# A change to a kernel

A Trainium2 kernel in Tile. Each change is traced through the code before it is run; then its result is given, and at the end why.

## The inputs

From the reference program:

~~~python
D_MODEL = 1024
BATCH = 1
SEQ = 256
DEPTH = 2
GRID_W = 64
CTX_LEN = 256
WIN_H = 8
WIN_W = 16
HD_A = 64
H_A = D_MODEL // 2 // HD_A
H_B = 4
DV_B = D_MODEL // 2 // H_B
DK_B = DV_B // 2
MLSTM_CHUNK = 64
HD_C = 128
H_C = D_MODEL // HD_C
KV_C = max(H_C // 4, 1)
Q_BLOCK = 128
ROPE_THETA = 10000.0
N_EXPERTS = 16
N_GROUPS = 4
EXP_PER_GROUP = N_EXPERTS // N_GROUPS
TOP_K = 2
D_FF_EXPERT = D_MODEL // 2
N_EVEN = (DEPTH + 1) // 2
N_ODD = DEPTH // 2
D_MIX = H_A * HD_A + H_B * DV_B
SIZES_EVEN = (H_A * HD_A, H_A * HD_A, H_A * HD_A,
              H_B * DK_B, H_B * DK_B, H_B * DV_B, H_B * DV_B, 4 * H_B)
D_IN_EVEN = sum(SIZES_EVEN)
SIZES_ODD = (H_C * HD_C, KV_C * HD_C, KV_C * HD_C)
D_IN_ODD = sum(SIZES_ODD)
EPS = 1e-6
NEG_BIG = -1e30
kernel_name = "hybrid_natten_mlstm_gqa_moe_prefix"
_drawn_inputs = setup_inputs
def setup_inputs(seed: int = 0) -> dict:
    key = jax.random.key(seed)
    ks = jax.random.split(key, 32)
    D = D_MODEL
    def nrm(k, shape, scale):
        return jax.random.normal(k, shape, jnp.float32) * scale
    i_b = nrm(ks[13], (N_EVEN, 2, H_B), 0.1)
    f_b = 3.0 + 3.0 * jax.random.uniform(ks[14], (N_EVEN, 2, H_B), jnp.float32)
    mlstm_gate_b = jnp.stack([i_b[:, 0], f_b[:, 0], i_b[:, 1], f_b[:, 1]], axis=1).reshape(N_EVEN, 4 * H_B)
    return {
        "x": nrm(ks[0], (BATCH, SEQ, D), 1.0),
        "c": nrm(ks[1], (BATCH, D), 1.0),
        "ctx": nrm(ks[2], (BATCH, CTX_LEN, D), 1.0),
        "c_ctx": nrm(ks[3], (D,), 1.0),
        "ada_w": nrm(ks[4], (DEPTH, D, 6 * D), 0.5 * D ** -0.5),
        "ada_b": nrm(ks[5], (DEPTH, 6 * D), 0.02),
        "norm_mix_g": 1.0 + nrm(ks[6], (DEPTH, D), 0.05),
        "norm_ffn_g": 1.0 + nrm(ks[7], (DEPTH, D), 0.05),
        "even_w_in": nrm(ks[8], (N_EVEN, D, D_IN_EVEN), D ** -0.5),
        "even_w_out": nrm(ks[9], (N_EVEN, D_MIX, D), D_MIX ** -0.5),
        "na_q_norm_g": 1.0 + nrm(ks[10], (N_EVEN, HD_A), 0.05),
        "na_k_norm_g": 1.0 + nrm(ks[11], (N_EVEN, HD_A), 0.05),
        "na_rpb": nrm(ks[12], (N_EVEN, H_A, 2 * WIN_H - 1, 2 * WIN_W - 1), 0.02),
        "mlstm_gate_b": mlstm_gate_b,
        "mlstm_norm_g": 1.0 + nrm(ks[15], (N_EVEN, H_B * DV_B), 0.05),
        "odd_w_in": nrm(ks[16], (N_ODD, D, D_IN_ODD), D ** -0.5),
        "odd_w_out": nrm(ks[17], (N_ODD, H_C * HD_C, D), (H_C * HD_C) ** -0.5),
        "gqa_q_norm_g": 1.0 + nrm(ks[18], (N_ODD, HD_C), 0.05),
        "gqa_k_norm_g": 1.0 + nrm(ks[19], (N_ODD, HD_C), 0.05),
        "router_w": nrm(ks[20], (D, N_EXPERTS), D ** -0.5),
        "router_b": nrm(ks[21], (N_EXPERTS,), 0.01),
        "exp_w1": nrm(ks[22], (DEPTH, N_EXPERTS, D, D_FF_EXPERT), D ** -0.5),
        "exp_w3": nrm(ks[23], (DEPTH, N_EXPERTS, D, D_FF_EXPERT), D ** -0.5),
        "exp_w2": nrm(ks[24], (DEPTH, N_EXPERTS, D_FF_EXPERT, D), D_FF_EXPERT ** -0.5),
    }
def setup_inputs(seed=0):
    import zlib
    import numpy as np
    out = dict(_drawn_inputs(seed))
    spreads = {}
    factors = {'na_q_norm_g': 8.0,
     'na_k_norm_g': 8.0,
     'na_rpb': 31.159,
     'mlstm_norm_g': 3.077,
     'gqa_q_norm_g': 8.0,
     'gqa_k_norm_g': 8.0}
    for name, (base, spread) in spreads.items():
        noise = np.random.default_rng([zlib.crc32(name.encode()), seed]).standard_normal(out[name].shape)
        drawn = base * np.exp(spread * noise) if base else spread * noise
        out[name] = __import__('jax').numpy.asarray(drawn.astype(out[name].dtype))
    for name, factor in factors.items():
        out[name] = (out[name] * factor).astype(out[name].dtype)
    return out
~~~

## The kernel

This version passes the check below. Parts that the changes do not touch are left out, as marked.

~~~python
import math
from contextlib import ExitStack
import concourse.bass as bass
import concourse.tile as tile
from concourse import mybir
F32 = mybir.dt.float32
F32R = mybir.dt.float32r
I32 = mybir.dt.int32
AF = mybir.ActivationFunctionType
OP = mybir.AluOpType
AX = mybir.AxisListType
PSUM = bass.MemoryType.PSUM
DRAM = bass.MemoryType.DRAM
P = 128
D = 1024
J = D // P
L = 256
S = 256
T = L + S
NB = T // P
# ... lines 21 to 23 left out
NE = 16
F = 512
EPS = 1e-6
NEG = -1e30
CAP, HALF = 128, 64
FAR = -3000.0
SMALL = (("c", (J, 2)), ("ada_b", (2, 6, J)), ("norm_mix", (2, J)), ("norm_ffn", (2, J)), ("na_q", (1,)), ("na_k", (1,)),
         ("mng", (H_B,)), ("gate_b", (1,)), ("rw", (J, 32)), ("rb", (NE,)), ("gqa", (2,)))
SMALLS = sum(math.prod(d) for _, d in SMALL)
CLR = 2
TA = 4
EARLY = [6,0,0,0,5,0,0,0]
BGA = [2]*4
BGM = [[0,1,0,1]]*4
RING3 = 4
# ... lines 39 to 45 stand in the diff
A1C=[2,1]*4
BGP=0
BGQ=0
PRE=2
YS=1
ADP=[0]*8
RINGX=1
PIN=1
# ... lines 54 to 76 left out
def _model(tc, nc, ctx, A, out, dbg):
    V, SC, PE, GP, SY = nc.vector, nc.scalar, nc.tensor, nc.gpsimd, nc.sync
    const = ctx.enter_context(tc.tile_pool(name="const", bufs=1, reuse_waits="tile"))
# ... lines 80 to 82 left out
    PB = {"a": 2, "t": 2, "o": 2, "pj": 1, "ad": 1}
    def pt_(shape, tag, dt=F32):
        return psum.tile(shape, dt, tag=tag, name=tag, bufs=PB[tag])
    def wt_(shape, tag, dt=F32):
        pool = cur["late"] if tag in cur.get("lt", ()) else cur["wk"]
        return pool.tile(shape, dt, tag=tag, name=tag, bufs=cur["wb"].get(tag, 1))
# ... lines 89 to 98 left out
    def slot_pool():
        rings.append(rings.pop(0))
# ... lines 101 to 104 left out
    def wtile(src, a, c, pool=None, t=None):
# ... lines 106 to 108 left out
        pin(SY.dma_start(t, src))
# ... lines 110 to 117 left out
    small, at_ = {}, 0
# ... lines 119 to 124 left out
        small[name] = t
# ... lines 126 to 128 left out
    slots = const.tile([P, P], F32, name="slots")
    GP.iota(slots, pattern=[[1, P]], base=0, channel_multiplier=0, allow_small_or_imprecise_dtypes=True)
    pidx = const.tile([P, 1], F32, name="pidx")
    GP.iota(pidx, pattern=[[0, 1]], base=0, channel_multiplier=1, allow_small_or_imprecise_dtypes=True)
    ident = const.tile([P, P], F32, name="ident")
    V.tensor_scalar(ident, jp, 0.0, None, op0=OP.is_equal)
    ones = const.tile([P, P], F32, name="ones")
# ... lines 136 to 140 left out
    V.tensor_scalar(home, pidx, float(T), None, op0=OP.add)
# ... lines 142 to 145 left out
    V.tensor_scalar(tri, jp, 0.0, None, op0=OP.is_gt)
    maskf = const.tile([P, P], F32, name="maskf")
    V.tensor_scalar(maskf, jp, 0.0, NEG, op0=OP.is_lt, op1=OP.mult)
    maskb = const.tile([P, P], F32, name="maskb")
    V.tensor_scalar(maskb, jp, 0.0, NEG, op0=OP.is_gt, op1=OP.mult)
# ... lines 151 to 156 left out
        x = const.tile(shape, F32, tag="nx%d" % math.prod(shape[1:]), name="nx", bufs=2)
        t = const.tile(shape, F32, tag="nt%d" % math.prod(shape[1:]), name="nt", bufs=2)
        V.tensor_scalar(x, src, mul, EPS, op0=OP.mult, op1=OP.add)
        V.tensor_scalar(dst.bitcast(I32), x.bitcast(I32), -0.5, float(0x5F3759DF), op0=OP.mult, op1=OP.add)
        for _ in range(3):
# ... lines 162 to 179 left out
    def square_sum(quads, j, tag, held=None):
        sq = wt_([P, T], tag)
        SC.activation(sq, XT[:, j, :], AF.Square)
        todo = {j: sq}
        if held is not None:
            held[j] = sq
            todo = dict(held) if len(held) == 4 else {}
# ... lines 187 to 189 left out
    def side_by_side(products):
        first = None
        for out, q, lhsT, rhs, start, stop in reversed(list(products)):
            with tc.issue_after(first.ins) if first else ExitStack():
                done = PE.matmul(out[32 * q:32 * q + 32, :], lhsT=lhsT, rhs=rhs, start=start, stop=stop)
            first = first or done
    def rstd_of(quads):
        n, nb = T, NB
# ... lines 198 to 206 left out
    def ada_tiles(l, g, pool=None):
        src = A["ada_w"][l].rearrange("(j p) c -> p j c", p=P)
        for k in range(J):
            yield wtile(src[:, k:k + 1, g * 2048:(g + 1) * 2048], 1, 2048, pool)
    def ada_group(l, g, tag="ad", tiles=None):
        ps = pt_([P, 512], tag)
# ... lines 213 to 217 left out
        pt = turned(ps, 512, "pj")
        for v in range(2):
            src = pt.rearrange("p jj (v h r) -> p v h jj r", v=2, h=2)[:, v, :, :, 0:2]
# ... lines 221 to 228 left out
    def splitw(w, eng=V):
        a, b = w.shape[1:] if len(w.shape) == 3 else (1, w.shape[1])
        both = []
# ... lines 232 to 260 left out
        PE.matmul(lp, lhsT=ones, rhs=prod, start=True, stop=True)
        V.tensor_reduce(lgb, lp.rearrange("p (m j e) -> p m e j", m=nm, j=J), axis=AX.X, op=OP.add)
        yield brow, lgb
    def moe_front(l, lat0, A2, pool):
        n0 = lat0 * L
        n, nm = T - n0, 2 - lat0
        nb = n // P
# ... lines 268 to 292 left out
        def finish(rt, put_row, brow, lgb):
# ... lines 294 to 307 left out
            R = lambda name, k=NE: rt.tile([P, nb, k], F32, name=name)
# ... lines 309 to 319 left out
            rank, gs, grank = R("rank"), R("gs", 4), R("grank", 4)
            msk, pos, wts = R("msk"), R("pos"), R("wts")
# ... lines 322 to 350 left out
    def extra_blocks(rt, msk, n, cap, tag, more=0):
        nb, nx = n // P, 2 * n // cap
        cn = pt_([P, NE], tag)
        for b in range(nb):
            PE.matmul(cn, lhsT=ones, rhs=msk[:, b, :], start=(b == 0), stop=(b == nb - 1))
        ext, inc, le = (rt.tile([P, NE], F32, name="ext"), rt.tile([P, NE], F32, name="inc"),
                        rt.tile([P, nx, NE], F32, name="le"))
        V.tensor_scalar(ext, cn, float(cap), None, op0=OP.is_gt)
        for k in range(2, n // cap):
            V.scalar_tensor_tensor(ext, cn, float(k * cap), ext, op0=OP.is_gt, op1=OP.add)
        V.tensor_tensor_scan(inc, ones[:, 0:NE], ext, 0.0, op0=OP.mult, op1=OP.add)
        V.tensor_tensor(le, inc[:, None, :].to_broadcast([P, nx, NE]), slots[:, 0:nx, None].to_broadcast([P, nx, NE]),
                        op=OP.is_le)
        lst = rt.tile([P, 3, nx], F32, name="lst")
        V.tensor_reduce(lst[:, 0, :], le, axis=AX.X, op=OP.add)
        V.tensor_tensor(le, le, ext[:, None, :].to_broadcast([P, nx, NE]), op=OP.mult)
        V.tensor_reduce(lst[:, 1, :], le, axis=AX.X, op=OP.add)
        V.tensor_tensor(lst[:, 2, :], slots[:, 0:nx], lst[:, 1, :], op=OP.subtract)
        V.tensor_scalar(lst[:, 2, :], lst[:, 2, :], 1.0, float(cap), op0=OP.add, op1=OP.mult)
        V.tensor_scalar(lst[:, 0, :], lst[:, 0, :], float(NE - 1), None, op0=OP.min)
        ctl = rt.tile([1, nx + 1 + more], I32, name="ctl")
        V.tensor_copy(ctl[:, 0:nx], lst[0:1, 0, :])
        V.tensor_copy(ctl[:, nx:nx + 1], inc[0:1, NE - 1:NE])
        return lst, ctl, nx
# ... lines 375 to 383 left out
        w1, w3, w2 = experts(l)
# ... lines 385 to 392 left out
    def moe_rows(finish, shift, rows, yacc, fst, st, rt, ahead1, tiles, pull):
        yr = None
        n, nb = T, NB
        w1, w3, w2 = experts(0)
        halves = {}
        def put_row(b, i, tp, r, shift):
            if i == 0:
                halves[b] = wt_([P, D], "xg")
            half = halves_of(halves[b], i)
# ... lines 402 to 407 left out
        pos, wts, msk = finish(rt, put_row, *shift)
# ... lines 409 to 442 left out
        def one_hot(pcol, gp=False):
            oh = wt_([P, P], "oh", F32R)
# ... lines 445 to 471 left out
        def x_turn(e):
            XH[e], XL[e] = wt_([P, J, P], "xh", F32R), wt_([P, J, P], "xl", F32R)
            for i in range(2):
                xt = pt_([P, 4, P], "a")
# ... lines 476 to 481 left out
                done = V.tensor_tensor(XL[e][:, s], xt, XH[e][:, s].bitcast(F32), op=OP.subtract)
            return done
        def up(e):
            H13[e] = []
            for _ in range(2):
                h_ = pt_([P, F], "o")
                H13[e].append(h_)
                for kk in range(4):
                    hi, lo = part()
                    for i in range(2):
                        k = 2 * kk + i
                        PE.matmul(h_, lhsT=XH[e][:, k, :], rhs=hi[:, i, :], start=(k == 0), stop=False)
                        PE.matmul(h_, lhsT=XH[e][:, k, :], rhs=lo[:, i, :], start=False, stop=False)
                        PE.matmul(h_, lhsT=XL[e][:, k, :], rhs=hi[:, i, :], start=False, stop=(k == J - 1))
# ... lines 496 to 499 left out
        def a_turn(e):
            at = pt_([P, 4, P], "pj")
            for k in range(4):
                PE.transpose(at[:, k, :], AC[e][:, k * P:(k + 1) * P], ident)
            AH[e], AL[e] = wt_([P, 4, P], "ah", F32R), wt_([P, 4, P], "al", F32R)
            SC.copy(AH[e], at)
            V.tensor_tensor(AL[e], at, AH[e].bitcast(F32), op=OP.subtract)
        def down_(e):
# ... lines 508 to 516 left out
            if e < NE - DIRECT:
                ys = wt_([P, D], "ys")
# ... lines 519 to 536 left out
        lst, ctl, nx = extra_blocks(rt, msk, n, CAP, "t")
        for _ in range(PRE):
            ahead.append(next(source))
        todo = nc.values_load(ctl[0:1, nx:nx + 1], min_val=0, max_val=nx)
        est = ExitStack()
        fb = est.enter_context(tc.tile_pool(name="fb0", bufs=1, reuse_waits="tile"))
        with tc.For_i(0, todo, 1) as it:
            e = nc.values_load(ctl[0:1, bass.ds(it, 1)], min_val=0, max_val=NE - 1)
            off = fb.tile([P, 1], F32, name="off")
            V.tensor_copy(off, lst[:, 2, bass.ds(it, 1)])
            px = fb.tile([P, nb], F32, name="px")
# ... lines 548 to 555 left out
            back = wt_([P, T], "y")
            way_back(ohs, back)
            xs = wt_([P, J, P], "xh")
            for i in range(2):
                xt = pt_([P, 4, P], "a")
# ... lines 561 to 564 left out
            for wsrc in (w1, w3):
                src = wsrc[bass.ds(e, 1)].rearrange("o p j f -> p (o j) f")
# ... lines 567 to 574 left out
            ac = wt_([P, F], "ac")
# ... lines 576 to 582 left out
            src = w2[bass.ds(e, 1)].rearrange("o p j d -> p (o j) d")
# ... lines 584 to 590 left out
            ys = wt_([P, D], "ys")
# ... lines 592 to 605 left out
        for e in range(NE + 1):
            if e < NE:
                up(e)
            if e + 1 < NE:
                x_turn(e + 1)
            if e == NE - 1:
                backs = wt_([P, 2, T], "xg", F32R)
                for d in range(NE - DIRECT, NE):
                    BACK[d] = wt_([P, T], "y", F32R) if d < NE - 2 else backs[:, NE - 1 - d, :]
                    way_back([one_hot(pos[:, b, d:d + 1]) for b in range(nb)], BACK[d])
            if e == NE:
                tiles = iter(list(tiles))
                ahead1(AH1)
                yr = [wslot().rearrange("p (a c) -> p a c", a=2) for _ in range(2)]
# ... lines 620 to 623 left out
            next(dn, None)
            if e < NE:
                gated(e)
            next(dn, None)
            next(dn, None)
            if e < NE:
                a_turn(e)
            next(dn, None)
            next(dn, None)
# ... lines 633 to 635 left out
        def put_back(j, es, first, last):
            for e in es:
                for y in Y[e]:
                    PE.matmul(acc[j], lhsT=y[:, j * P:(j + 1) * P], rhs=BACK[e], start=first, stop=last and y is Y[e][1],
                              skip_group_check=True)
                    first = False
        def sums(j):
            for b in range(nb):
                PE.matmul(acc[j][:, b * P:(b + 1) * P], lhsT=yr[b // 2][:, b % 2, j * P:(j + 1) * P], rhs=ident,
                          start=False, stop=b == nb - 1, skip_group_check=True)
        quads, held = pt_([P, T], "ad"), {}
        tags = ("a", "a", "o", "o", "pj", "t", "t", "a")
        for j0, j1 in ((0, 6), (6, 8)):
            for j in range(j0, j1):
                acc[j] = pt_([P, T], tags[j])
                put_back(j, range(NE - DIRECT, NE - 1), True, False)
            for j in range(j0, j1):
                put_back(j, (NE - 1,), False, False)
# ... lines 654 to 658 left out
    def moe_chip(finish, shift, fst, rt, rowp):
        n, nb = S, S // P
        w1, w3, w2 = experts(1)
        r_hi = rowp.tile([P, nb, D], F32R, name="r_hi")
        r_lo = rowp.tile([P, nb, D], F32R, name="r_lo")
        def put_row(b, i, tp, r, shift):
            t = wt_([P, F], "ac").rearrange("p (k q) -> p k q", k=J)
            hi, lo = halves_of(r_hi[:, b], i), halves_of(r_lo[:, b], i)
            V.scalar_tensor_tensor(t, tp, r, shift, op0=OP.mult, op1=OP.add)
            SC.copy(hi, t)
            GP.tensor_tensor(lo, t, hi.bitcast(F32), op=OP.subtract)
        pos, wts, msk = finish(rt, put_row, *shift)
        fst.close()
        fb = fst.enter_context(tc.tile_pool(name="fb1", bufs=1, reuse_waits="tile"))
        if RING4:
            ring4 = fst.enter_context(tc.tile_pool(name="ring4", bufs=RING4, reuse_waits="tile"))
            rings.extend([ring4] * RING4)
# ... lines 676 to 700 stand in the diff
                        for r in (r_hi, r_lo):
                            PE.matmul(xt[:, jj], lhsT=r[:, b, j * P:(j + 1) * P], rhs=oh[:, b],
                                      start=(b == 0 and r is r_hi), stop=(b == nb - 1 and r is r_lo))
                SC.copy(x[:, nj * q:nj * q + nj], xt)
                yield
        def up(hs, xs, load):
            for half in range(2):
                ws = [load(), load()]
                for h, x in zip(hs, xs):
                    for i in range(4):
                        k = 4 * half + i
# ... lines 712 to 717 stand in the diff
            a = ac[64:128].rearrange("p (k q) -> p k q", k=4)
            SC.activation(a, chunks(h[0:64]), AF.Silu)
            V.tensor_tensor(a, a, chunks(h[64:128]), op=OP.mult)
            return ac
        def a_turn(ac):
            at = pt_([P, 4, HALF], "ad")
            for k in range(4):
                PE.transpose(at[:, k, :], ac[64:128, k * P:(k + 1) * P], ident[64:128, 64:128])
            a = wt_([P, 4, HALF], "at")
            SC.copy(a, at)
            return a
        def row_of(w, i):
            return w[i][:, 0, :] if isinstance(w, list) else w[:, i, :]
        def down_pair(both, load, shared):
            y = [pt_([P, 512], "o") for _ in range(2)]
            ws = {(q, i): load() for q in range(2) for i in range(2 - shared)}
            for q, c in [(q, c) for c in range(2) for q in range(2)]:
                ws.setdefault((q, 1), ws[q, 0])
                for k in (2 * q, 2 * q + 1):
# ... lines 737 to 742 stand in the diff
            for q in range(2):
                w = load()
                for k in (2 * q, 2 * q + 1):
                    for c in range(2):
                        PE.matmul(y[64 * c:64 * c + 64, :], lhsT=a[:, k, :], rhs=w[:, k % 2, c * 512:(c + 1) * 512],
                                  start=(k == 0), stop=(k == 3))
            return y
        def weighted(ys, we):
            yh, yl = (wt_([P, D], t, F32R) for t in ("yh", "yl"))
            for c, y in enumerate(ys):
                s = slice(c * 512, (c + 1) * 512)
                SC.activation(yh[:, s], y, AF.Copy, scale=we)
                V.scalar_tensor_tensor(yl[:, s], y, we, yh[:, s].bitcast(F32), op0=OP.mult, op1=OP.subtract)
            return yh, yl
        def put_back(yh, yl, backs, last):
            for j in range(J):
                for y in (yh, yl):
                    if len(backs) == 1:
                        l, back = y[:, j * P:(j + 1) * P], backs[0]
                    else:
                        l, back = y[:, j % 4 * P:(j % 4 + 1) * P], backs[j // 4]
                    PE.matmul(acc[j // 2][:, j % 2, :], lhsT=l, rhs=back, start=False, stop=last and y is yl,
                              skip_group_check=True)
# ... lines 766 to 786 stand in the diff
        early.extend(wtile(*src) if i not in (XS, YT) else None for i, src in enumerate(srcs))
        if XS < 12:
# ... lines 789 to 862 stand in the diff
                px = fb.tile([P, nb, 1], F32, name="px")
                V.tensor_copy(px, pos[:, :, bass.ds(e, 1)])
# ... lines 865 to 880 stand in the diff
                V.tensor_copy(we, wp[:, S:S + 1])
                back = wt_([P, 2, S], "back")
                for c in range(2):
                    V.tensor_scalar(back[:, c, :], wp[:, 0:S], pslot[:, 1 + c:2 + c], None, op0=OP.is_equal)
                s1, s3, s2 = (w[bass.ds(e, 1)].rearrange("o p j f -> p (o j) f") for w in (w1, w3, w2))
                ex = [w[bass.ds(e, 1)].rearrange("o p j f -> p (o j) f") for w in (w1, w3, w2)]
                srcs = [(w[:, 4 * q:4 * q + 4, :], 4, F) for q in range(2) for w in ex[0:2]]
# ... lines 888 to 894 stand in the diff
                for j in range(J):
                    o = pt_([P, S], "a")
                    PE.matmul(o, lhsT=ys[:, j % 4 * P:(j % 4 + 1) * P], rhs=back[:, j // 4, :], start=True, stop=True)
# ... lines 898 to 925 stand in the diff
        for c in range(2):
            w, y = load(), pt_([P, 256], "o")
            for k in range(4):
                for i in range(2):
                    PE.matmul(y[64 * i:64 * i + 64, :], lhsT=ats[0][:, k, :], rhs=w[:, k, 256 * i:256 * i + 256],
                              start=(k == 0), stop=(k == 3))
            s = slice(256 * c, 256 * c + 256)
            SC.activation(yh[:, s], y, AF.Copy, scale=we)
            V.scalar_tensor_tensor(yl[:, s], y, we, yh[:, s].bitcast(F32), op0=OP.mult, op1=OP.subtract)
# ... lines 935 to 945 left out
    zp = m0.enter_context(tc.tile_pool(name="zp", bufs=1, reuse_waits="tile"))
    qz = [zp.tile([P, 2, T], F32, tag="qz", name="qz", bufs=5) for _ in range(4)]
    oa_hi, oa_lo = {}, {}
    mqz = [zp.tile([P, T], F32, tag="mqz", name="mqz", bufs=H_B) for _ in range(H_B)]
    mo = [zp.tile([P, T], F32, tag="mo", name="mo", bufs=H_B) for _ in range(H_B)]
    wk = m0.enter_context(tc.tile_pool(name="wk", bufs=2, reuse_waits="tile"))
    cur.update(wk=wk, wb={"hi": 2, "lo": 2, "y": 3, "p": 3, "mx": 4, "sm": 4, "rd": 4, "rn": 2})
    rstd = token_rstd()
    for _ in ada_group(0, 0):
        pass
    qsel = const.tile([P, 2], F32, name="qsel")
    V.tensor_scalar(qsel, hsel[:, 0:2], small["na_q"], HD_A ** -0.5, op0=OP.mult, op1=OP.mult)
    msel = const.tile([P, 2], F32, name="msel")
    V.tensor_scalar(msel, hsel[:, 0:2], DK_B ** -0.5, None, op0=OP.mult)
    mng, gbias = small["mng"], small["gate_b"]
    A1, B1 = affine(0, 0, "mix")
    mst = ExitStack()
    mp = mst.enter_context(tc.tile_pool(name="mp", bufs=1, reuse_waits="tile"))
    mk = mp.tile([P, 2, T], F32, name="mk")
    mv = mp.tile([P, NB, H_B, DV_B + 1], F32, name="mv")
    cols = mp.tile([P, 3, NB, 64], F32, name="cols")
# ... lines 967 to 975 left out
    for j in range(J):
        if j == 1:
            parts.append(splitw(w[:, :, P:256]))
        y = wt_([P, T], "y")
        for m, eng in enumerate((V, GP)):
# ... lines 981 to 984 left out
        V.tensor_tensor(h_lo[j], y, h_hi[j].bitcast(F32), op=OP.subtract)
# ... lines 986 to 992 left out
    def mm3(ps, hi, lo, xhi, xlo, first, last, flip=False):
        f = (lambda a, b, **k: PE.matmul(ps, lhsT=b, rhs=a, **k)) if flip else (lambda a, b, **k: PE.matmul(ps, lhsT=a, rhs=b, **k))
        f(hi, xhi, start=first, stop=False)
        f(lo, xhi, start=False, stop=False)
        f(hi, xlo, start=False, stop=last)
    first = [pt_([P, T], t) for t in ("pj", "o")]
    for k in range(J):
        for ps, (hi, lo) in zip(first, parts):
# ... lines 1001 to 1003 left out
        ps = pt_([P, T], tag)
# ... lines 1005 to 1008 left out
        ps = [pt_([P, 512], t) for t in ("pj", "o", "a", "o")]
# ... lines 1010 to 1027 left out
        for _ in range(n):
# ... lines 1029 to 1049 left out
        side_by_side((quads, m, hsel, sq, True, True) for m, sq in enumerate(sqs))
# ... lines 1051 to 1063 left out
    def attention(pr):
        nb_ = ap.tile([P, 2, 6, 64], F32, tag="nab", name="nab", bufs=2)
        SY.dma_start(nb_, A["nabias"][:, 2 * pr:2 * pr + 2])
        for lat in range(2):
# ... lines 1068 to 1097 left out
            if not lat:
                both = zp.tile([P, 2, T], F32R, tag="qz", name="oa", bufs=5)
# ... lines 1100 to 1109 left out
    def gates():
# ... lines 1111 to 1115 left out
        for r in range(2):
            src = wg.rearrange("p j (r fi x) -> p j r fi x", r=2, fi=2)[:, :, r]
# ... lines 1118 to 1120 left out
        ps = pt_([P, T], "pj")
        for k in range(J):
            mm3(ps, ghi[:, k, :], glo[:, k, :], h_hi[k], h_lo[k], k == 0, k == J - 1)
        V.tensor_scalar(gz, ps, gbias, None, op0=OP.add)
# ... lines 1125 to 1129 left out
        V.tensor_scalar(b_, a_, 1.0, None, op0=OP.add)
        V.tensor_scalar(c_, b_, -1.0, None, op0=OP.add)
        V.tensor_tensor(c_, a_, c_, op=OP.subtract)
        SC.activation(a_, b_, AF.Ln)
        V.reciprocal(b_, b_)
        V.tensor_tensor(c_, c_, b_, op=OP.mult)
        V.tensor_tensor(a_, a_, c_, op=OP.add)
# ... lines 1137 to 1146 left out
        V.tensor_tensor_scan(fc, one, lf, 0.0, op0=OP.mult, op1=OP.add)
# ... lines 1148 to 1181 left out
        V.tensor_scalar(jp, ones, dep, 0.0, op0=OP.mult, op1=OP.mult)
# ... lines 1183 to 1188 left out
    for pr in range(4):
# ... lines 1190 to 1193 left out
        for _ in range(2):
            next(filler, None)
            bg(BGA[pr])
    for _ in filler:
# ... lines 1198 to 1216 left out
        pr = h // 2
# ... lines 1218 to 1274 left out
        V.tensor_tensor(t, tp, mo[h], op=OP.mult)
# ... lines 1276 to 1278 left out
        V.tensor_tensor(om_lo[h], t, om_hi[h].bitcast(F32), op=OP.subtract)
# ... lines 1280 to 1326 left out
    for j, _ in enumerate(parts_[6]):
# ... lines 1328 to 1331 left out
        for _ in range(EARLY[j]):
# ... lines 1333 to 1335 left out
    rt = st.enter_context(tc.tile_pool(name="rt0", bufs=1, reuse_waits="tile"))
    wk = st.enter_context(tc.tile_pool(name="ew0", bufs=2, reuse_waits="tile"))
    cur.update(wk=wk, wb={"y": 1, "xg": 4, "xh": XHB, "xl": XHB, "ys": YSB, "hi": HLB, "lo": HLB, "oh": 4, "ah": 2, "al": 2, "ac": ACB, "idx": 6, "we": 6},
               lt=("ys", "ah", "al", "ac", "oh", "idx", "we"))
# ... lines 1340 to 1352 left out
    wk = m1.enter_context(tc.tile_pool(name="wk1", bufs=2, reuse_waits="tile"))
    cur.update(wk=wk, lt=(), wb={"hi": 2, "lo": 2, "x": XB, "y": 2, "sq": SQB, "p": PBUF, "mx": 4, "sm": 4, "pT": 2})
# ... lines 1355 to 1386 left out
        ps = pt_([P, n], tag)
# ... lines 1388 to 1391 left out
        V.tensor_scalar(dst, ps, g, None, op0=OP.mult)
# ... lines 1393 to 1398 left out
        PE.matmul(rp, lhsT=rot, rhs=d, start=True, stop=True)
# ... lines 1400 to 1402 left out
        V.tensor_tensor(d, d, t, op=OP.add)
    def heads(todo, tags, other=iter(())):
# ... lines 1405 to 1413 left out
        back = None
        for i, h in enumerate(todo):
# ... lines 1416 to 1422 left out
            back = sq, dst, t0, at_[h]
# ... lines 1424 to 1435 left out
        ps = [pt_([P, 256], t) for t in ("pj", "o", "ad", "o")]
        for half in range(2):
# ... lines 1438 to 1445 left out
    def attend(h):
        kv = h // (H_C // KV_C)
        pT = wt_([P, NB, S], "pT")
        for b in range(2):
# ... lines 1450 to 1460 left out
            for c in range(NB):
                PE.transpose(tp[:, c, :], p[:, c * P:(c + 1) * P], ident)
            (SC.copy if b else V.tensor_copy)(pT[:, :, b * P:(b + 1) * P], tp)
        o = pt_([P, S], "o")
        for c in range(NB):
            PE.matmul(o, lhsT=v1[:, c, kv * P:(kv + 1) * P], rhs=pT[:, c, :], start=(c == 0), stop=(c == NB - 1))
        o_hi[h] = c1.tile([P, S], F32R, tag="q1", name="o_hi", bufs=H_C)
        SC.copy(o_hi[h], o)
        V.tensor_tensor(o_lo[:, h, :], o, o_hi[h].bitcast(F32), op=OP.subtract)
    w_out1 = A["odd_w_out"][0].rearrange("(j p) c -> p j c", p=P)
    def out_half1(k0):
        for c in range(2):
            w = wtile(w_out1[:, k0:k0 + 4, c * 512:(c + 1) * 512], 4, 512)
            for m in range(4):
                hi, lo = splitw(w[:, :, m * P:(m + 1) * P])
                ps = pt_([P, S], ("pj", "o")[m % 2] if k0 else "pj")
# ... lines 1477 to 1479 left out
                yield
    ada = ada_group(1, 1, A1T, ada_tiles(1, 1, ring2))
    other = normed(0)
    front = heads((0, 1, 2, 3, 8, 9), ("t", "pj"), other)
    next(front)
    rstd = rstd_of(quads)
    for _ in normed(1):
        pass
    for i, _ in enumerate(front):
        bg(A1A[i])
    for m in range(KV_C):
        bc = pt_([P, T], "t")
        spread(bc, lambda b: rk1[:, m, b:b + 1].to_broadcast([P, P]), NB)
        V.tensor_tensor(k1[:, m, :], k1[:, m, :], bc, op=OP.mult)
    values()
    qs = heads((4, 5, 6, 7), ("pj",))
    next(qs)
    for h in range(4):
        attend(h)
        next(qs)
        bg(A1B[h])
    for _ in qs:
# ... lines 1502 to 1507 left out
    for h in range(4, H_C):
        attend(h)
        for i in range(2):
            next(filler)
# ... lines 1512 to 1515 left out
    A2, B2 = affine(1, 3, "ffn")
    *_, shift = moe_shift(1, 1, frp, "pj", B2)
    step, finish = moe_front(1, 1, A2, frp)
    with tc.issue_after(last_exp["q"].ins):
        SC.activation(nothing, ones[:, 0:1], AF.Sigmoid)
    for j, _ in enumerate(out_half1(4)):
        step(j)
    m1.close()
# ... lines 1524 to 1534 stand in the diff
    zero = wt_([P, P], "row")
    GP.memset(zero, 0.0)
    moe_chip(finish, shift, fst, rt, wk)
    fst.close()
    st.close()
def layout(inputs):
    import numpy as np
    a = {k: np.asarray(v) for k, v in inputs.items()}
# ... lines 1543 to 1545 left out
    r["xT"] = np.ascontiguousarray(np.concatenate([a["ctx"][0], a["x"][0]], axis=0).T)
# ... lines 1547 to 1551 left out
    r["smalls"] = np.ascontiguousarray(np.concatenate([
        np.stack([rows(a["c_ctx"]), rows(a["c"][0])], axis=2).reshape(P, -1),
# ... lines 1554 to 1556 left out
        np.broadcast_to(a["router_b"], (P, NE)), a["gqa_q_norm_g"][0][:, None], a["gqa_k_norm_g"][0][:, None]], axis=1))
# ... lines 1558 to 1561 left out
    rpb = np.concatenate([a["na_rpb"][0], np.full((H_A, 15, 1), NEG, np.float32)], axis=2)
# ... lines 1563 to 1569 left out
    t = np.arange(S)
    ang = np.concatenate([(t // 64).astype(f32)[:, None] * inv, (t % 64).astype(f32)[:, None] * inv], axis=1)
    r["rope"] = np.ascontiguousarray(np.stack([np.repeat(np.cos(ang).T, 2, axis=0), np.repeat(np.sin(ang).T, 2, axis=0)], axis=1))
# ... lines 1573 to 1577 left out
def kernel(**inputs):
# ... lines 1579 to 1581 left out
    from concourse import mybir as _mybir
    from concourse.bass_utils import run_bass_kernel_spmd as _run
# ... lines 1584 to 1588 left out
    out = nc.dram_tensor("out_0_dram", (D, S), F32, kind="ExternalOutput").ap()
# ... lines 1590 to 1593 left out
~~~

## The check

Each version is built for the chip and then run in the instruction-level simulator with its race detector on. The run must end, and the outputs must be finite and agree with the reference within bounds. A version can fail by a data race, a semaphore race, a deadlock, NaN or inf, wrong values, a read of memory that it has not written, or a refusal by the build. The simulator fills memory that was never written with NaN and refuses most reads of bytes that still belong to an earlier tile. Tile gives a tile its slot at its first write; tiles of one tag take their slots in the order in which the code first writes them, while other ready work may be reordered; a deadlock over slots is found when the kernel is built.

## Change 1, to the kernel above

~~~diff
--- before.py
+++ after.py
@@ -39,7 +39,6 @@
 DIRECT = 2
 LOOPAT=1
 LOOK1=4
-SHP=12
 A1T='a'
 A1A=[2,2,2,2,1,0]
 A1B=[0]*4
@@ -676,25 +675,27 @@
         acc = [pt_([P, 2, S], t) for t in ("a", "a", "t", "t")]
         for t in acc:
             PE.matmul(t, lhsT=zero, rhs=zero[:, None, :].to_broadcast([P, 4, P]), start=True, stop=False, skip_group_check=True)
-        LAST = NE - 1
-        SHARED = SHP
-        XTRA = SHARED + 1
-        PAIRS = [(2 * i, 2 * i + 1) for i in range(8)] + [(NE,)]
+        QUART = HALF // 2
+        FIX, MED = 2, 5
+        DYN = NE - FIX
+        SMALL0 = FIX + 2 + MED - 1
+        LANES = SMALL0 + DYN - 1 - MED + 1
+        LAST = LANES - 1
+        GROUPS = [(2 * i, 2 * i + 1) for i in range(LAST // 2)] + [(LAST,)]
         OH, X = {}, {}
-        def expert_of(p):
-            return 0 if p in (SHARED, XTRA) else LAST - p if p < SHARED else NE + 1 - p
-        def pick(ps, cols):
-            oh = wt_([P, nb, 4, HALF], "oh", F32R)[:, :, 0:len(ps)]
-            V.tensor_tensor(oh, slots[:, None, None, 0:HALF].to_broadcast([P, nb, len(ps), HALF]),
-                            cols.to_broadcast([P, nb, len(ps), HALF]), op=OP.is_equal)
-            x = wt_([P, J, 4, HALF], "x")[:, :, 0:len(ps)]
+        def pick(ps, cols, width=HALF):
+            m = len(ps)
+            oh = wt_([P, nb, 4 * HALF], "oh", F32R)[:, :, 0:m * width].rearrange("p b (l r) -> p b l r", r=width)
+            V.tensor_tensor(oh, slots[:, None, None, 0:width].to_broadcast([P, nb, m, width]),
+                            cols.to_broadcast([P, nb, m, width]), op=OP.is_equal)
+            x = wt_([P, J, 4 * HALF], "x")[:, :, 0:m * width]
             for i, p in enumerate(ps):
-                OH[p], X[p] = (oh, i), x[:, :, i, :]
-            yield from picked(oh, x, len(ps))
-        def picked(oh, x, ne):
-            nj = 8 // ne
+                OH[p], X[p] = (oh, i), x[:, :, i * width:(i + 1) * width]
+            yield from picked(oh.rearrange("p b l r -> p b (l r)"), x, m * width)
+        def picked(oh, x, cols):
+            nj = 1 << (512 // cols).bit_length() - 1
             for q in range(J // nj):
-                xt = pt_([P, nj, ne, HALF], "pj")
+                xt = pt_([P, nj, cols], "pj")
                 for jj in range(nj):
                     j = nj * q + jj
                     for b in range(nb):
@@ -712,6 +713,13 @@
                         for c in range(2):
                             PE.matmul(h[64 * c:64 * c + 64, :], lhsT=x[:, k, :], rhs=ws[c][:, i, :],
                                       start=(k == 0), stop=(k == J - 1))
+        def up_small(h, xs, load):
+            for half in range(2):
+                ws = [[load(), load()] for _ in xs]
+                for i in range(4):
+                    k = 4 * half + i
+                    side_by_side((h, 2 * c + e, xs[e][:, k, :], ws[e][c][:, i, :], k == 0, k == J - 1)
+                                 for e in range(2) for c in range(2))
         def gated(h):
             ac = wt_([P, F], "ac")
             chunks = lambda t: t.rearrange("p (q k) -> p k q", k=4)
@@ -737,6 +745,14 @@
                     for i, a in enumerate(both):
                         PE.matmul(y[c][64 * i:64 * i + 64, :], lhsT=a[:, k, :], rhs=row_of(ws[q, i], k % 2)[:, c * 512:(c + 1) * 512],
                                   start=(k == 0), stop=(k == 3))
+            return y
+        def down_small(a, load):
+            y = pt_([P, 512], "o")
+            for q in range(2):
+                ws = [load() for _ in range(2)]
+                for k in (2 * q, 2 * q + 1):
+                    side_by_side((y, 2 * c + e, a[:, k, QUART * e:QUART * (e + 1)], ws[e][:, k % 2, c * 512:(c + 1) * 512],
+                                  k == 0, k == 3) for e in range(2) for c in range(2))
             return y
         def down_one(a, load):
             y = pt_([P, 512], "o")
@@ -766,21 +782,20 @@
         def pass_tiles():
             ex = {}
             def of(w, p):
-                if p < 4:
-                    return w[expert_of(p)]
-                return w[bass.ds(ex[p], 1)].rearrange("o p j f -> p (o j) f")
-            for es in PAIRS:
-                es = [e for e in es if e != XTRA]
+                return w[p] if p < FIX else w[bass.ds(ex[p], 1)].rearrange("o p j f -> p (o j) f")
+            for es in GROUPS:
+                es = [e for e in es if e != FIX + 1]
                 for e in es:
-                    if e > 3:
-                        c = nx + 1 + expert_of(e)
-                        ex[e] = nc.values_load(ctl[0:1, c:c + 1], engines=[mybir.EngineType.SP], min_val=0, max_val=LAST)
-                    for q in range(2):
-                        for w in (w1, w3):
-                            yield of(w, e)[:, 4 * q:4 * q + 4, :], 4, F
+                    if e >= FIX:
+                        c = nx + 1 + e
+                        ex[e] = nc.values_load(ctl[0:1, c:c + 1], engines=[mybir.EngineType.SP], min_val=0, max_val=NE - 1)
+                small = SMALL0 <= es[0] < LAST
+                for e, q in [(e, q) for q in range(2) for e in es] if small else [(e, q) for e in es for q in range(2)]:
+                    for w in (w1, w3):
+                        yield of(w, e)[:, 4 * q:4 * q + 4, :], 4, F
                 for q in range(2):
                     for e in es:
-                        yield (of(w2, e)[:, 2 * q:2 * q + 2, :], 2, D) if e < NE else (of(w2, e)[:, :, q * 512:(q + 1) * 512], 4, 512)
+                        yield (of(w2, e)[:, 2 * q:2 * q + 2, :], 2, D) if e < LAST else (of(w2, e)[:, :, q * 512:(q + 1) * 512], 4, 512)
         tiles, early = pass_tiles(), []
         load = lambda: early.pop(0) if early else wtile(*next(tiles))
         srcs = [next(tiles) for _ in range(12)]
@@ -789,74 +804,112 @@
             early[XS] = wtile(*srcs[XS], t=wt_([P, 2048], "x"))
         if YT < 12:
             early[YT] = [wtile(srcs[YT][0][:, i:i + 1], 1, D, t=wt_([P, D], t)) for i, t in enumerate(("yh", "yl"))]
-        first = pick(range(4), pos[:, :, 12:16][:, :, ::-1, None])
+        first = pick(range(FIX), pos[:, :, 0:FIX, None])
         for _ in first:
             pass
-        lst, ctl, nx = extra_blocks(rt, msk, n, HALF, "ad", NE + 1)
         R = lambda name, *k: rt.tile([P, *k], F32, name=name)
-        taken, xe, fl = R("taken", 1), R("xe", 1), R("fl", NE + 1)
-        own, other = R("own", NE), R("other", NE)
-        V.tensor_scalar(taken, lst[:, 0, 0:1], LAST - 3.5, None, op0=OP.is_lt)
-        V.tensor_tensor(xe, lst[:, 0, 0:1], taken, op=OP.mult)
-        V.tensor_scalar(own, slots[:, 0:NE], xe, None, op0=OP.is_equal)
-        V.tensor_scalar(other, slots[:, 0:NE], xe, None, op0=OP.not_equal)
-        V.tensor_tensor(fl[:, 0:NE], slots[:, 0:NE], other, op=OP.mult)
-        V.tensor_copy(fl[:, 0:1], xe)
-        V.tensor_copy(fl[:, NE:], taken)
-        V.tensor_copy(ctl[:, nx + 1:], fl[0:1, :])
-        off, pw, pt = R("offx", 1), R("pw", 2, nb, 32), R("pwt", 2, nb, NE)
-        V.scalar_tensor_tensor(off, taken, 1e6, lst[:, 2, 0:1], op0=OP.mult, op1=OP.add)
+        cn = pt_([P, NE], "ad")
+        for b in range(nb):
+            PE.matmul(cn, lhsT=ones, rhs=msk[:, b, :], start=(b == 0), stop=(b == nb - 1))
+        key, rank = R("key", DYN), R("rankx", DYN)
+        sq_ = [P, DYN, DYN]
+        both = wt_([P, F], "ac")[:, 0:2 * DYN * DYN].rearrange("p (t r e) -> p t r e", t=2, r=DYN)
+        ahead_, perm = both[:, 0], both[:, 1]
+        V.scalar_tensor_tensor(key, cn[:, FIX:], float(NE), slots[:, 0:DYN], op0=OP.mult, op1=OP.subtract)
+        V.tensor_tensor(ahead_, key[:, None, :].to_broadcast(sq_), key[:, :, None].to_broadcast(sq_), op=OP.is_gt)
+        V.tensor_reduce(rank, ahead_, axis=AX.X, op=OP.add)
+        V.tensor_tensor(perm, rank[:, None, :].to_broadcast(sq_), slots[:, 0:DYN, None].to_broadcast(sq_), op=OP.is_equal)
+        nx = 16
+        ctl = rt.tile([1, nx + 1 + LANES], I32, name="ctl")
+        who, byrank = ahead_, R("byrank", DYN)
+        V.tensor_tensor(who, perm, slots[:, None, FIX:NE].to_broadcast(sq_), op=OP.mult)
+        V.tensor_reduce(byrank, who, axis=AX.X, op=OP.add)
+        def lanes_of(put):
+            put(FIX, 0, 1)
+            put(FIX + 2, 1, MED - 1)
+            put(SMALL0, MED + 1, DYN - 1 - MED)
+            put(LAST, MED, 1)
+        lanes_of(lambda l, r, m: V.tensor_copy(ctl[:, nx + 1 + l:][:, 0:m], byrank[0:1, r:r + m]))
+        pw, pr = R("pw", 2, nb, 32), R("pwr", 2, nb, DYN)
+        y = wt_([P, T], "y")
+        pt = y[:, 0:nb * DYN * DYN].rearrange("p (b r e) -> p b r e", b=nb, r=DYN)
         V.memset(pw, FAR)
         for t, src in enumerate((pos, wts)):
-            V.tensor_tensor(pt[:, t], src, own[:, None, :].to_broadcast([P, nb, NE]), op=OP.mult)
-        V.tensor_reduce(pw[:, :, :, SHARED], pt, axis=AX.X, op=OP.add)
-        V.tensor_copy(pw[:, 1, :, XTRA], pw[:, 1, :, SHARED])
-        V.tensor_scalar(pw[:, 0, :, XTRA], pw[:, 0, :, SHARED], off, 1e6, op0=OP.subtract, op1=OP.add)
-        for t, src in enumerate((pos, wts)):
-            V.tensor_tensor(pt[:, t], src, other[:, None, :].to_broadcast([P, nb, NE]), op=OP.mult)
-            for p0, p1 in ((0, SHARED), (XTRA + 1, NE + 1)):
-                e0, e1 = expert_of(p1 - 1), expert_of(p0) + 1
-                swap = pw[:, t, :, p0:p1]
-                V.tensor_tensor(swap, src[:, :, 0:1].to_broadcast([P, nb, p1 - p0]),
-                                own[:, None, e0:e1][:, :, ::-1].to_broadcast([P, nb, p1 - p0]), op=OP.mult)
-                V.tensor_tensor(swap, swap, pt[:, t, :, e0:e1][:, :, ::-1], op=OP.add)
+            for b in range(nb):
+                V.tensor_tensor(pt[:, b], perm, src[:, b, None, FIX:].to_broadcast(sq_), op=OP.mult)
+            V.tensor_reduce(pr[:, t], pt, axis=AX.X, op=OP.add)
+            V.tensor_copy(pw[:, t, :, 0:FIX], src[:, :, 0:FIX])
+        lanes_of(lambda l, r, m: V.tensor_copy(pw[:, :, :, l:l + m].rearrange("p t b l -> p (t b) l"),
+                                               pr[:, :, :, r:r + m].rearrange("p t b l -> p (t b) l")))
+        V.tensor_copy(pw[:, 1, :, FIX + 1], pw[:, 1, :, FIX])
+        V.tensor_scalar(pw[:, 0, :, FIX + 1], pw[:, 0, :, FIX], float(HALF), None, op0=OP.subtract)
         V.tensor_scalar(pw[:, 0], pw[:, 0], 1e3, None, op0=OP.min)
         pp = pt_([32, S], "ad")
         for b in range(nb):
             PE.transpose(pp[:, b * P:(b + 1) * P], pw[:, 0, b, :], ident)
         SC.copy(posT[0:32], pp)
+        cap, over, ext, inc = R("cap", NE), R("over", NE), R("ext", NE), R("inc", NE)
+        V.memset(cap, float(HALF))
+        V.tensor_scalar(over[:, FIX:], rank, float(MED), float(QUART), op0=OP.is_le, op1=OP.mult)
+        V.tensor_scalar(cap[:, FIX:], rank, 0.0, float(HALF), op0=OP.is_equal, op1=OP.mult)
+        V.scalar_tensor_tensor(cap[:, FIX:], over[:, FIX:], float(QUART), cap[:, FIX:], op0=OP.add, op1=OP.add)
+        V.tensor_tensor(over, cn, cap, op=OP.subtract)
+        V.tensor_scalar(ext, over, 0.0, None, op0=OP.is_gt)
+        for k in range(1, n // HALF):
+            V.scalar_tensor_tensor(ext, over, float(k * HALF), ext, op0=OP.is_gt, op1=OP.add)
+        V.tensor_tensor_scan(inc, ones[:, 0:NE], ext, 0.0, op0=OP.mult, op1=OP.add)
+        le, lst = y[:, 0:nx * NE].rearrange("p (x e) -> p x e", e=NE), R("lst", 3, nx)
+        sq_ = [P, nx, NE]
+        V.tensor_tensor(le, inc[:, None, :].to_broadcast(sq_), slots[:, 0:nx, None].to_broadcast(sq_), op=OP.is_le)
+        V.tensor_reduce(lst[:, 0, :], le, axis=AX.X, op=OP.add)
+        V.tensor_tensor(le, le, ext[:, None, :].to_broadcast(sq_), op=OP.mult)
+        V.tensor_reduce(lst[:, 1, :], le, axis=AX.X, op=OP.add)
+        V.tensor_tensor(lst[:, 2, :], slots[:, 0:nx], lst[:, 1, :], op=OP.subtract)
+        V.tensor_tensor(le, slots[:, None, 0:NE].to_broadcast(sq_), lst[:, 0, :, None].to_broadcast(sq_), op=OP.is_equal)
+        V.tensor_tensor(le, le, cap[:, None, :].to_broadcast(sq_), op=OP.mult)
+        V.tensor_reduce(lst[:, 1, :], le, axis=AX.X, op=OP.add)
+        V.scalar_tensor_tensor(lst[:, 2, :], lst[:, 2, :], float(HALF), lst[:, 1, :], op0=OP.mult, op1=OP.add)
+        V.tensor_scalar(lst[:, 0, :], lst[:, 0, :], float(NE - 1), None, op0=OP.min)
+        V.tensor_copy(ctl[:, 0:nx], lst[0:1, 0, :])
+        V.tensor_copy(ctl[:, nx:nx + 1], inc[0:1, NE - 1:NE])
         def way(es):
             m = len(es)
+            small = SMALL0 <= es[0] < LAST
             wp = pt_([P, S + 1], "ad")
-            for c in range(2):
+            w = QUART if small else HALF
+            for c in range(P // w):
                 e = es[c % m]
                 oh, i = OH[e]
                 for b in range(nb):
-                    PE.matmul(wp[64 * c:64 * c + 64, S:], lhsT=oh[:, b, i].bitcast(F32), rhs=pw[:, 1, b, e:e + 1],
+                    PE.matmul(wp[w * c:w * c + w, S:], lhsT=oh[:, b, i].bitcast(F32), rhs=pw[:, 1, b, e:e + 1],
                               start=(b == 0), stop=(b == nb - 1))
             row = wt_([P, P], "row", F32R)
-            V.tensor_copy(row.rearrange("p (m r) -> p m r", m=m), ident[:, es[0]:es[0] + m, None].to_broadcast([P, m, P // m]))
+            r = P // w // m
+            V.tensor_copy(row.rearrange("p (r m w) -> p r m w", r=r, m=m),
+                          ident[:, None, es[0]:es[0] + m, None].to_broadcast([P, r, m, w]))
             PE.matmul(wp[:, 0:S], lhsT=row, rhs=posT, start=True, stop=True)
             we = wt_([P, 1], "we")
             V.tensor_copy(we, wp[:, S:])
             back = wt_([P, 2, S], "back", F32R)
             backs = []
-            for c in range(2 // m):
-                V.tensor_scalar(back[:, c, :], wp[:, 0:S], pslot[:, (0 if m == 2 else 1 + c):][:, 0:1], None, op0=OP.is_equal)
+            for c in range(r):
+                V.tensor_scalar(back[:, c, :], wp[:, 0:S], pslot[:, (3 if small else 1 if m == 1 else 0) + c:][:, 0:1], None, op0=OP.is_equal)
                 backs.append(back[:, c, :])
             return we, backs
         def columns(ps):
             return pw[:, 0, :, ps[0]:ps[-1] + 1][:, :, :, None]
         def later():
-            for ps in (range(4, 8), range(8, 12), range(12, 16), range(16, 17)):
+            for ps in (range(2, 6), range(6, SMALL0)):
                 yield from pick(ps, columns(ps))
+            small = range(SMALL0, LAST)
+            yield from pick(small, columns(small), QUART)
+            yield from pick((LAST,), columns((LAST,)))
         dst = out.rearrange("(j p) t -> p j t", p=P)
         def residual1(j, ps):
             V.scalar_tensor_tensor(XT[:, j, L:], ps, mod[1][:, 5, j, 1:2], XT[:, j, L:], op0=OP.mult, op1=OP.add)
         def further():
             todo = nc.values_load(ctl[0:1, nx:nx + 1], min_val=0, max_val=nx)
-            start = nc.values_load(ctl[0:1, nx + 1 + NE:], min_val=0, max_val=1)
-            with tc.For_i(start, todo, 1) as it:
+            with tc.For_i(0, todo, 1) as it:
                 e = nc.values_load(ctl[0:1, bass.ds(it, 1)], min_val=0, max_val=NE - 1)
                 off = fb.tile([P, 1], F32, name="off")
                 V.tensor_copy(off, lst[:, 2, bass.ds(it, 1)])
@@ -865,16 +918,15 @@
                 V.tensor_scalar(px, px, off, None, op0=OP.subtract)
                 wx = fb.tile([P, nb, 1], F32, name="wx")
                 V.tensor_copy(wx, wts[:, :, bass.ds(e, 1)])
-                oh = fb.tile([P, nb, 1, HALF], F32R, name="ohf")
-                x = wt_([P, J, 1, HALF], "y")
-                V.tensor_tensor(oh, slots[:, None, None, 0:HALF].to_broadcast([P, nb, 1, HALF]),
-                                px[:, :, :, None].to_broadcast([P, nb, 1, HALF]), op=OP.is_equal)
-                for _ in picked(oh, x, 1):
+                oh = fb.tile([P, nb, HALF], F32R, name="ohf")
+                x = wt_([P, J, HALF], "y")
+                V.tensor_tensor(oh, slots[:, None, 0:HALF].to_broadcast([P, nb, HALF]), px.to_broadcast([P, nb, HALF]), op=OP.is_equal)
+                for _ in picked(oh, x, HALF):
                     pass
                 wp = pt_([P, S + 2], "ad")
                 for b in range(nb):
                     for c in range(2):
-                        PE.matmul(wp[64 * c:64 * c + 64, S:S + 1], lhsT=oh[:, b, 0].bitcast(F32), rhs=wx[:, b, :],
+                        PE.matmul(wp[64 * c:64 * c + 64, S:S + 1], lhsT=oh[:, b].bitcast(F32), rhs=wx[:, b, :],
                                   start=(b == 0), stop=(b == nb - 1))
                 spread(wp, lambda b: px[:, b, :].to_broadcast([P, P]), nb)
                 we = fb.tile([P, 1], F32, name="wef")
@@ -888,7 +940,7 @@
                 srcs += [(ex[2][:, 2 * q:2 * q + 2, :], 2, D) for q in range(2)]
                 load = lambda: wtile(*srcs.pop(0))
                 h = pt_([P, F], "o")
-                up([h], [x[:, :, 0, :]], load)
+                up([h], [x], load)
                 y = down_one(a_turn(gated(h)), load)
                 ys = wt_([P, F], "ac")
                 SC.activation(ys, y, AF.Copy, scale=we)
@@ -898,28 +950,31 @@
                     residual1(j, o)
                 SY.dma_start(dst, XT[:, :, L:])
         picks, prev = later(), None
-        for n_, es in enumerate(PAIRS):
-            shared = XTRA in es
+        for es in GROUPS:
+            shared, small = FIX in es, SMALL0 <= es[0] < LAST
             acs = []
             if shared:
                 hs = [pt_([P, F], "o") for _ in es]
                 up(hs, [X[e] for e in es], load)
                 acs = [gated(h) for h in hs]
+                put_back(*prev, False)
             else:
-                for e in es:
+                for e in es[0:1] if small else es:
                     h = pt_([P, F], "o")
-                    up([h], [X[e]], load)
+                    if small:
+                        up_small(h, [X[e] for e in es], load)
+                    else:
+                        up([h], [X[e]], load)
                     acs.append(gated(h))
                     if prev and e == es[0]:
                         put_back(*prev, False)
-            if shared:
-                put_back(*prev, False)
             we, backs = way(es)
             ats = [a_turn(acs[0])]
             next(picks, None)
             if len(es) == 2:
-                ats.append(a_turn(acs[1]))
-                ys = down_pair(ats, load, shared)
+                if not small:
+                    ats.append(a_turn(acs[1]))
+                ys = [down_small(ats[0], load)] if small else down_pair(ats, load, shared)
                 next(picks, None)
                 prev = (*weighted(ys, we), backs)
         yh, yl = (wt_([P, F], t, F32R) for t in ("yh", "yl"))
@@ -1524,11 +1579,13 @@
     st = ExitStack()
     rt = st.enter_context(tc.tile_pool(name="rt1", bufs=1, reuse_waits="tile"))
     wk = st.enter_context(tc.tile_pool(name="ew1", bufs=1, reuse_waits="tile"))
-    pslot = wk.tile([P, 3], F32, name="pslot")
+    pslot = wk.tile([P, 5], F32, name="pslot")
     V.memset(pslot, FAR)
     for q in range(2):
         for c in (0, 1 + q):
             V.tensor_scalar(pslot[64 * q:64 * q + 64, c:c + 1], pidx[64 * q:64 * q + 64], -64.0 * q, None, op0=OP.add)
+    for q in range(4):
+        V.tensor_scalar(pslot[32 * q:32 * q + 32, 3 + q // 2:4 + q // 2], pidx[32 * q:32 * q + 32], -32.0 * q, None, op0=OP.add)
     posT = wk.tile([P, S], F32R, name="posT")
     GP.memset(posT.bitcast(F32), 0.0)
     cur.update(wk=wk, wb={"y": 1, "oh": 2, "x": 2, "ac": 2, "at": 3, "back": 2, "we": 2})
~~~

### Trace

1. The diff, hunk by hunk.
   - `SHP=12` is removed.
   - Lane constants: `PAIRS` and `expert_of` give way to `QUART`, `FIX`, `MED`, `DYN`, `SMALL0`, `LANES`, `LAST` and `GROUPS`. `pick` and `picked` take a width and a column count (tags "oh", "x", PSUM "pj").
   - New `up_small` and `down_small` use PSUM tag "o", four 32-partition quadrants each.
   - `pass_tiles` gets a new order of weight tiles and new `ctl` indices.
   - The first pick now covers `range(FIX)`. The ranking, `ctl`, `pw`, `cap`, `ext` and `lst` are computed inline (PSUM "ad", SBUF "ac", "y", pool rt). `way` and `later` handle 32-row lanes.
   - `further` starts its loop at 0 and has new shapes for `oh` and `x`.
   - The group loop runs over `GROUPS` and has a small branch.
   - `pslot` grows from 3 to 5 columns.

2. Constants. `DYN` = 14, `SMALL0` = 2+2+5-1 = 8, `LANES` = 8+14-1-5+1 = 17, `LAST` = 16. `GROUPS` is (0,1), (2,3), ..., (14,15), (16,). Lanes 0 and 1 are experts 0 and 1. Lanes 2 and 3 share rank 0. Lanes 4 to 7 are ranks 1 to 4, lanes 8 to 15 are ranks 6 to 13, and lane 16 is rank 5. `lanes_of` puts (2,0,1), (4,1,4), (8,6,8) and (16,5,1), and all 14 ranks are placed.

3. Ranking. `key` = 16*count - index, so keys are distinct. `ahead_[r,e]` is key[e] > key[r], its sum over e is the rank, and `perm[r,e]` is rank[e] == r. `who` overwrites `ahead_` after the reduce has read it. "ac" holds 512 floats and 392 are used. In "y", 2*196 = 392 and later 16*16 = 256 of 512 are used. `cap` comes to 128 for rank 0, 64 for ranks 1 to 5 and 32 beyond. The largest overflow, 224, gives four blocks, which the tests against 0, 64, 128 and 192 count. These indices hold.

4. Does `cn` deadlock with `pp`? Both use "ad", which has one buffer, and `V.tensor_tensor(over, cn, cap, op=OP.subtract)` is written after the transposes into `pp`. The release of `cn` waits for that subtract. The subtract needs `cn`, `cap` and `rank`, and none of them comes from `pp` or `posT`. Ready Vector work may be placed before the blocked transposes, so no cycle follows.

5. Shapes in `picked`. `nj = 1 << (512 // cols).bit_length() - 1` parses as a shift by bit_length minus one. For cols = 256 this gives nj = 2 and four trips of q. For cols = 128, nj = 4 and two trips. For cols = 64, nj = 8 and one trip. Each `xt` is 512 fp32, one PSUM bank, the most one matmul output may take by the Trainium skill's PSUM page. The `yield` stands inside the q loop after `SC.copy(x[:, nj * q:nj * q + nj], xt)`, so one `next` writes exactly nj of the eight chunks.

6. Is each x complete before its `up` reads it? The first pick covers lanes 0 and 1 and is drained by `for _ in first: pass`, so group (0,1) reads written data. `later()` then starts with `range(2, 6)`: m = 4, width 64, cols 256, hence four yields of two chunks.

7. The loop by hand. Group (0,1) is not shared and not small. After `ats = [a_turn(acs[0])]` comes the first `next(picks, None)`: `OH[2..5]` and `X[2..5]` are set and chunks 0 and 1 are written. After `down_pair` comes the second: chunks 2 and 3 are written. Nothing else in the trip advances `picks`; `load`, `way`, `weighted` and `put_back` do not touch it.

8. Group (2,3): `shared = FIX in es` is true, so `up(hs, [X[e] for e in es], load)` runs before any further `next`. In `up`, `k = 4 * half + i` runs 0 to 7 with `lhsT=x[:, k, :]`. Half 0 reads chunks 0 to 3, which are written. Half 1 reads chunks 4 to 7 of the same tile, and the code has not yet issued their `SC.copy`. Those copies come from the third and fourth `next`, later in this trip.

9. Could the scheduler cure this by moving the copies earlier? Dependencies follow the order in which the code traces accesses. The matmul reading chunk 4 precedes the copy that writes it, so the copy is a write after a read and must wait for it. The read finds no writer in this tile on any schedule.

10. Does anything else write those bytes under this tile? `x` is a fresh `wt_([P, J, 4 * HALF], "x")`, and its only writer is `picked`. Tag "x" has two buffers, used before by the first pick and, when `XS < 12`, by a weight tile. The slot therefore holds either another tile's data or never-written bytes. The value of `XS` is left out and changes only what the slot holds.

11. Compare with the old count. The first pick then covered four lanes, two groups, so four `next` calls matched the four yields of the following pick. Now the first pick serves one group while the following pick still needs four calls.

12. The pattern recurs. Group (2,3) finishes pick 2..5 with calls 3 and 4. Group (4,5), with calls 5 and 6, finishes lanes 6 and 7. Group (6,7), with calls 7 and 8, writes only chunks 0 to 3 of the small pick. Group (8,9) then enters `up_small` with k up to 7 and again reads unwritten chunks 4 to 7. Calls 9 and 10 finish it, and call 11 writes lane 16 in time.

13. Weight order. For small groups `pass_tiles` yields q, then e, then (w1, w3). `up_small` loads `[[load(), load()] for _ in xs]` per half, which matches. `down_small` loads e0, e1 per q, which also matches. The first twelve tiles are exactly group (0,1) with static experts, so no `ctl` is read before it is written.

14. Small-lane layout. `side_by_side` writes quadrant 2c+e. `gated` uses h[0:64] for w1 and h[64:128] for w3, each with both experts. `down_small` puts column half c, expert e on quadrant 2c+e. `pslot` column 3+q//2 holds pidx-32q on quadrant q, and `row` is ordered (r m w) with r = 2. With two `backs`, `put_back` takes `j % 4` columns and `backs[j // 4]`. All of this agrees. Each quadrant's group has its own `start`, and the skill's PSUM page states that groups in different quadrants of one bank are independent.

15. Legality of new operands. `over` takes one PSUM input, as the Vector engine allows. No GpSimd instruction touches PSUM in the new lines. Partition starts are multiples of 32. The added rt tiles are small and the pool total cannot be formed.

16. Weighing. The certain fault, on every schedule, is the second half of `up` in group (2,3), which reads chunks 4 to 7 of X before their copies. The same fault follows in group (8,9). No build refusal or deadlock was found ahead of it. The forecast is a failure by a read of memory not written in this tile.

Verdict before the run: it reads memory that it has not written, or goes out of bounds (chance of passing: 4 in 100).

### Result

The version read memory that it had not written, or went out of bounds.

~~~text
RuntimeError: Attempt to read data for sbuf tensor x_8586 (id: 1571) accessed memory that's potentially conflicting with
  - x_8412 (line 87, 
~~~

## Trying a fix

Step 8 found this fault: x_8586 is likely the tile of lanes 2 to 5, read too early by `up` in group (2,3), and x_8412 an earlier tag "x" tile from line 87, step 10's slot neighbour. The message is cut there. Two extra advances cure step 12's recurrence too.

~~~diff
--- before.py
+++ after.py
@@ -976,5 +976,6 @@
                     ats.append(a_turn(acs[1]))
                 ys = [down_small(ats[0], load)] if small else down_pair(ats, load, shared)
-                next(picks, None)
+                for _ in range(1 if prev else 3):
+                    next(picks, None)
                 prev = (*weighted(ys, we), backs)
         yh, yl = (wt_([P, F], t, F32R) for t in ("yh", "yl"))
~~~

The yields are 4, 2, 4 and 1. Group (0,1) now makes four calls and later pairs two each, so the totals 4, 6, 8, 10 and 12 complete every pick before its `up`. Each new "x" or "oh" tile still begins after the last written use of the tile two before it. No tile is added. The extra copies follow `down_pair`, so a weight tile in "x" is already used. A hidden fault in the small lanes remains the main risk. Chance of passing: 80 in 100.

The patched version passed the check.

The run confirms the count: with four calls in group (0,1), every pick is complete before its `up` in the simulator; the patched version was not run on a chip. The patch cures the fault and keeps the whole change. It gives up the placing of two advances, which now stand before `weighted` in that group. "Each new "x" or "oh" tile still begins after the last written use" rests on `XS`, which is left out: the first `next` precedes `down_pair`.

## Why change 1 failed

The deciding rule is the checker's rule on bytes of an earlier tile, together with the code's order: a read takes only what earlier lines wrote to that tile, and a copy traced after the read must wait for it. Before the change, the first pick's two groups left four calls ahead of the next tile's first reader, and that protected these lines.

A chip would be harmed: the matmuls precede the copies and use stale bytes of an earlier tile, activations or weights, for half of the contraction (not run).

The trace in hindsight. Steps 5 to 8 decided it: four yields against two calls before `up`. Step 12 rightly carried the same count to group (8,9), where the small pick has only two of four yields. The patched version removes that too: lanes 6 and 7 are already finished in group (2,3), so the two calls each of groups (4,5) and (6,7) all go to the small pick.

One false step. Step 3: "The largest overflow, 224, gives four blocks". Cap 32 needs rank 6 or more, so seven experts share at most 256 * 2 = 512 choices. The count is at most 73 and the overflow at most 41. The largest overflow is 256 - 64 = 192, three blocks; the threshold at 192 is never exceeded.

Step 10 left `XS` open. The message settles that an earlier "x" tile lay there, though not which one. The patched version keeps the code of steps 4, 13 and 14, which settles their doubts in the simulator.

To carry over. When a change resizes the groups that a generator prefetches, count its yields against the `next` calls made before each first reader, group by group. A first pick that covers fewer groups leaves fewer calls before the following tile is read.
